# A change to a kernel

A Trainium2 kernel in Tile. Each change is traced through the code before it is run; then its result is given, and at the end why.

## The inputs

From the reference program:

~~~python
D_MODEL = 1024
BATCH = 1
SEQ = 1024
DEPTH = 1
DEC_BATCH = 8
DEC_SEQ = 4
PAST_LEN = 8192
PAGE_SIZE = 128
A_WIDTH = D_MODEL // 2
A_GROUPS = 4
A_GROUP_DIM = A_WIDTH // A_GROUPS
CHUNK = 128
B_HEADS = 8
HEAD_DIM = 64
B_WIDTH = B_HEADS * HEAD_DIM
KV_HEADS = 2
GQA = B_HEADS // KV_HEADS
BLOCK = 64
N_SELECT = 16
WINDOW = 512
CMP_HIDDEN = HEAD_DIM
N_KV_SLOTS = 6
N_PAGED_SLOTS = 4
QBLOCK = 128
D_FF = ((8 * D_MODEL // 3) + 127) // 128 * 128
CONV_W = 3
EPS = 1e-6
NEG = -1e30
FORCE_SCORE = 1e4
PAD_POS = -(2 ** 30)
KV_COLS = N_KV_SLOTS * KV_HEADS * HEAD_DIM
IN_COLS = 2 * A_WIDTH + B_WIDTH + KV_COLS + 3 * B_HEADS + 2 * D_MODEL
SPLIT_IDX = (2 * A_WIDTH, 2 * A_WIDTH + B_WIDTH, 2 * A_WIDTH + B_WIDTH + KV_COLS,
             2 * A_WIDTH + B_WIDTH + KV_COLS + 3 * B_HEADS)
kernel_name = "hybrid_gmlp_nsa_convffn_adaln_step"
~~~

The reference program's inputs, by name, type and shape:

~~~text
x_prompt: float32 [1, 1024, 1024]
x_sample: float32 [8, 4, 1024]
cache_kv: float32 [1, 640, 128, 4, 2, 64]
state_kv_win: float32 [1, 8, 512, 2, 2, 64]
state_ffn_conv: float32 [1, 8, 2, 5632]
page_table: int32 [8, 64]
c_prompt: float32 [1, 1024]
c_sample: float32 [8, 1024]
w_ada: float32 [1, 1024, 6144]
b_ada: float32 [1, 6144]
g_norm1: float32 [1, 1024]
w_in: float32 [1, 1024, 4376]
ln_v_g: float32 [1, 512]
ln_v_b: float32 [1, 512]
w_spatial: float32 [1, 4, 128, 128]
b_spatial: float32 [1, 4, 128]
cmp_pe: float32 [1, 2, 64, 64]
cmp_w1: float32 [1, 2, 64, 64, 64]
cmp_b1: float32 [1, 2, 64]
cmp_w2: float32 [1, 2, 64, 64]
cmp_b2: float32 [1, 2, 64]
w_branch_a: float32 [1, 512, 1024]
w_branch_b: float32 [1, 512, 1024]
w_out: float32 [1, 1024, 1024]
g_norm2: float32 [1, 1024]
w_up: float32 [1, 1024, 5632]
w_conv: float32 [1, 3, 5632]
b_conv: float32 [1, 5632]
w_down: float32 [1, 2816, 1024]
g_final: float32 [1024]
~~~

## The kernel

This version passes the check below. Parts that the changes do not touch are left out, as marked.

~~~python
from contextlib import ExitStack
import concourse.bass as bass
import concourse.tile as tile
from concourse import mybir
F32 = mybir.dt.float32
F32R = mybir.dt.float32r
BF = mybir.dt.bfloat16
I32 = mybir.dt.int32
AF = mybir.ActivationFunctionType
OP = mybir.AluOpType
AX = mybir.AxisListType
PSUM = bass.MemoryType.PSUM
R = 1056
NP = 1024
CH = ((0, 384), (384, 768), (768, 1056))
HR, HB = 528, 264
HQ = 304
# ... lines 18 to 20 left out
US = 2265
S2, S3 = 4, 2
EARLY = 8
TILES = (4, 5, 1, 6, 0, 7, 2, 3)
# ... lines 25 to 29 left out
class TP:
# ... lines 31 to 33 left out
    def __call__(self, shape, dt=F32, tag=None, bufs=None):
        TP.count += 1
        kw = {"name": f"t{TP.count}"}
        if tag is not None:
            kw["tag"] = tag
            kw["bufs"] = bufs
        return self.pool.tile(shape, dt, **kw)
    def release(self):
        self.pool.release()
def step_kernel(tc, A):
# ... lines 44 to 53 left out
    def behind(ins):
        queue = ExitStack()
        for i in ins:
            queue.enter_context(tc.issue_after(i.ins))
        return queue
    def new_pool(name, side=None):
        kw = {} if side is None else {"side": side}
        return TP(tc.alloc_tile_pool(name=name, bufs=1, reuse_waits="tile", **kw))
    dram = TP(tc.alloc_tile_pool(name="dram", bufs=1, space=bass.MemoryType.DRAM))
    def psum_pool(n):
        return TP(tc.alloc_tile_pool(name=f"psum{n}", bufs=1, reuse_waits="tile", space=PSUM))
    psum = psum_pool(0)
    def pA():
        return psum([128, 512], F32, "A", 4)
# ... lines 68 to 75 left out
    C = new_pool("consts")
    C2 = new_pool("consts2", "right")
    S = new_pool("slots")
    NS = 24
    def slot(dt=F32):
        return S([128, R], dt, "S", NS)
    ident = C([128, 128])
    pool.memset(ident, 1.0)
    pool.affine_select(out=ident, in_=ident, pattern=[[-1, 128]], compare_op=OP.is_equal,
                       fill=0.0, base=0, channel_multiplier=1)
    identb = C2([128, 128], BF)
# ... lines 87 to 89 left out
    maskb = C2([128, 256], BF)
    pool.memset(maskb, 0.0)
    pool.affine_select(out=maskb[:, 0:128], in_=maskb[:, 0:128], pattern=[[1, 128]],
                       compare_op=OP.is_gt, fill=NEG, base=0, channel_multiplier=-1)
    pool.affine_select(out=maskb[:, 128:256], in_=maskb[:, 128:256], pattern=[[-1, 128]],
                       compare_op=OP.is_ge, fill=NEG, base=0, channel_multiplier=1)
    rep = C2([128, 128])
    pool.memset(rep, 0.0)
    for kk in range(-3, 4):
        pool.affine_select(out=rep, in_=rep, pattern=[[-1, 128]], compare_op=OP.not_equal,
                           fill=1.0, base=32 * kk, channel_multiplier=1)
    cg4 = C2([128, 4])
# ... lines 102 to 104 left out
    cmp01 = C2([128, 8, 16], BF)
    pool.memset(cmp01, 1.0)
    pool.affine_select(out=cmp01, in_=cmp01, pattern=[[128, 8], [-64, 16]], compare_op=OP.is_ge,
                       fill=0.0, base=1 - 64, channel_multiplier=1)
    cmpadd = C2([128, 8, 16], BF)
    dve.tensor_scalar(cmpadd, cmp01, -1.0, -NEG, op0=OP.add, op1=OP.mult)
    tmpi = new_pool("ints", "right")
    pi = tmpi([128, 1], I32)
    pool.iota(pi, pattern=[[0, 1]], base=0, channel_multiplier=1)
    ci = tmpi([128, 128], I32)
    pool.iota(ci, pattern=[[1, 128]], base=0, channel_multiplier=0)
# ... lines 116 to 130 left out
    grp = C2([128, 128])
# ... lines 132 to 134 left out
    new_win = C2([128, 2, 32], BF)
# ... lines 136 to 140 left out
    new_sel = C2([128, 8, 32], BF)
# ... lines 142 to 146 left out
    old_win = C2([128, 4])
# ... lines 148 to 153 left out
    bt_sel = C2([128, 2, 128])
# ... lines 155 to 158 left out
    head01 = C2([128, 8])
    c_raw = col(0, 127)
    dve.tensor_scalar(head01, c_raw[:, 0:8], p_head, None, op0=OP.is_equal)
    tri32 = C2([128, 32])
# ... lines 163 to 166 left out
    tmpi.release()
    W = new_pool("weights", "right")
    wq, RAWS = sync, 4
    R1 = new_pool("r1", "right")
    R0 = new_pool("r0")
    hblk = R1([32, 2, 64])
    pool.memset(hblk, 1.0)
    pool.affine_select(out=hblk, in_=hblk, pattern=[[-16, 2], [0, 64]], compare_op=OP.is_ge,
                       fill=0.0, base=0, channel_multiplier=1)
    pool.affine_select(out=hblk, in_=hblk, pattern=[[16, 2], [0, 64]], compare_op=OP.is_ge,
                       fill=0.0, base=15, channel_multiplier=-1)
    cT = R0([128, 8, 9])
    sync.dma_start(cT, A["cT"])
    X = R0([128, 8, R])
    xs = [X[:, k] for k in range(8)]
    def x_load(c):
        a, b = CH[c]
# ... lines 184 to 187 left out
    bada = C2([128, 48])
# ... lines 189 to 191 left out
    sc = C2([128, 8, 32])
# ... lines 193 to 198 left out
    WP = 524
    def ada_load(ch, raw, per, queue):
        tiles = []
        for p0 in range(0, 8, per):
            t = raw()
            queue.dma_start(t, A["w_ada"][ch][:, p0 * 512:(p0 + per) * 512])
            tiles.append(t)
        return tiles
    def ada_chunk(ch, tiles, per, own, bank, bank2):
        ps = bank()
        for h in range(2):
            for g in range(4):
                k = 4 * h + g
                mm(ps[32 * g:32 * g + 32], sc[:, k], tiles[k // per][:, (k % per) * 512:(k % per + 1) * 512],
                   h == 0, h == 1)
        modev = own()
        yield act.copy(modev, ps)
# ... lines 216 to 254 left out
    def newton_rsqrt(v, n):
# ... lines 256 to 261 left out
        roots.append(dve.scalar_tensor_tensor(y, t, 1.5, y, op0=OP.add, op1=OP.mult))
# ... lines 263 to 270 left out
    def split(t, hi, lo):
        act.copy(hi, t)
        dve.tensor_tensor(lo, t, hi.bitcast(F32), op=OP.subtract)
    RB = R0([128, R])
    def x_stats(c):
        a, b = CH[c]
# ... lines 277 to 284 left out
    def x_mult(c):
        a, b = CH[c]
        for k in range(8):
            (pool if k % 3 == 2 else dve).tensor_tensor(xs[k][:, a:b], xs[k][:, a:b], RB[:, a:b], op=OP.mult)
    def wload(src, n):
        raw = W([128, WP], F32, "raw", RAWS)[:, 0:n]
        wq.dma_start(raw, src)
        hi = W([128, WP], F32R, "hi", 4)[:, 0:n]
        lo = W([128, WP], F32R, "lo", 4)[:, 0:n]
        split(raw, hi, lo)
        return hi, lo
    def rows_weights(ch):
        return [wload(A["w_rows"][ch][:, p0 * 262:(p0 + 2) * 262], 524) for p0 in range(0, 8, 2)]
    half = lambda: slot()[:, 0:1024]
    early = {ch: ada_load(ch, half, 2, sync) for ch in (0, 2, 1, 3)}
    wr = rows_weights(2)
    x_stats(0)
    for n, ch in enumerate((0, 2, 1, 3)):
        if n < 2:
            x_stats(n + 1)
        for _ in ada_chunk(ch, early[ch], 2, lambda: slot()[:, 0:512], pU, pT):
            pass
        if n == 1:
            with behind(roots[-1:]):
                for c in range(3):
                    x_mult(c)
    ptab = C2([8, 64], I32)
    act.dma_start(ptab, A["pt"])
    dve.tensor_scalar(ptab, ptab, 0, 639, op0=OP.max, op1=OP.min)
    w1s = [slot() for _ in range(4)]
# ... lines 315 to 318 left out
    w2 = C2([128, 2, 64])
# ... lines 320 to 322 left out
    b1 = C2([128, 1])
    act.dma_start(b1, A["b1"])
    b2k = C2([128, 1])
    for h in range(2):
        act.dma_start(b2k[64 * h:64 * h + 64], A["b2"][0:64])
    b2v = C2([128, 2, 64])
# ... lines 329 to 332 left out
    hh = [slot(F32R) for _ in range(8)]
    hl = [slot(F32R) for _ in range(8)]
    def h_tile(k, a, b):
# ... lines 336 to 345 left out
        hi = act.copy(hh[k][:, a:b], t)
        return hi, (pool if k % 3 == 2 else dve).tensor_tensor(hl[k][:, a:b], t, hh[k][:, a:b].bitcast(F32),
                                                                 op=OP.subtract)
    def weights_t(src, K):
        hi, lo = [], []
        for p0 in range(0, K, 4):
            n = min(4, K - p0)
            a, b = wload(src[:, p0 * 128:(p0 + n) * 128], n * 128)
            for i in range(n):
                hi.append(a[:, i * 128:(i + 1) * 128])
                lo.append(b[:, i * 128:(i + 1) * 128])
        return hi, lo
    def products(w, xh, xl, a, b, evac, behind=(), bank=pA):
        ps = bank()[:, 0:b - a]
        K = len(xh)
        for k in reversed(range(K)):
            with ExitStack() as queue:
                for step, ins in behind:
                    if K - 1 - k >= step:
# ... lines 365 to 369 left out
    def dense(src, K, xh, xl, evac, load_weights=weights_t):
        w = load_weights(src, K)
        for a, b in CH:
# ... lines 373 to 376 left out
    G = C2([128, 9, 24])
    vs_new = C2([128, 256])
    dve.memset(vs_new, 0.0)
    def rows(ch, steps=[(tt, k) for tt in range(9) for k in range(8)]):
        hi, lo = [], []
        for a, b in wr:
            for i in range(2):
                hi.append(a[:, i * 262:(i + 1) * 262])
                lo.append(b[:, i * 262:(i + 1) * 262])
        banks = {}
        for tt, k in steps:
            n = 128 if tt < 8 else 32
            c0 = tt * 128
            x0 = min(c0, R - 128)
            if k == 0:
                banks[tt] = pA()[:, 0:262]
            ps = banks[tt]
            mm(ps, hh[k][:, x0:x0 + 128], hi[k], k == 0, False)
            mm(ps, hh[k][:, x0:x0 + 128], lo[k], False, False)
            mm(ps, hl[k][:, x0:x0 + 128], hi[k], False, k == 7)
# ... lines 397 to 410 left out
            pool.dma_start(A["o_rows"][ch - 2][c0:c0 + n], rk)
# ... lines 412 to 422 left out
    KC, VC = slot(), slot()
# ... lines 424 to 427 left out
    b1t = C2([128, 1])
    pages, starts, freed = ([], [], []), [], {}
    def load_pages(items, after=None, share=(1, 4, 6), depth=2):
        for n in range(0, len(items), 4):
            i = items[n][2]
# ... lines 433 to 438 left out
                    ptab[i // 64:i // 64 + 1, i % 64:i % 64 + 4], engines=[kind],
                    min_val=0, max_val=639, skip_runtime_bounds_check_because="the table was clamped on chip")[1]
            with ExitStack() as order:
                if len(before) >= depth:
                    order.enter_context(tc.issue_after(before[-depth].ins))
                if own and after is not None:
                    order.enter_context(tc.issue_after(after.ins))
                rs = load()
            for (dst, src, _), r in zip(items[n:n + 4], rs):
                d = queue.dma_start(dst, src[bass.ds(r, 1)].rearrange("g p c -> p (g c)"))
            before.append(d)
            starts.append(d)
    hidden = []
    paged = {}
    def compress_load(n):
        b, half = n // 2, n % 2
# ... lines 455 to 461 stand in the diff
            compress_load(n)
        st, home = paged.pop(n)
        ps = pU()
        for d in range(32):
            for s in range(2):
                m = mm(ps[64 * s:64 * s + 64, 0:128], w1(d, s),
                       st[:, :, s * 128 + 4 * d:s * 128 + 4 * d + 4], d == 0, d == 31)
            if d == 0 and hidden:
                compress_end(m)
        return n, ps, home
    def compress_act(n, ps, home):
        g = small(128, "pa", 3).rearrange("p (h c) -> p h c", h=2) if n == 15 else PG([128, 2, 64], F32, "g", 1)
        freed[home] = act.activation(g.rearrange("p h n -> p n h"), ps[:, 0:128].rearrange("p (n h) -> p n h", h=2),
                                     AF.Gelu_apprx_tanh, bias=b1t)
        hidden.append((n, g))
    def compress_end(m=None, bank=None):
        n, g = hidden.pop()
        b, half = n // 2, n % 2
        q0 = 64 * half
        pt = (bank or (pT if n >= 14 else pU))()
        with behind([m] if m else []):
            for h in range(2):
                mm(pt[64 * h:64 * h + 64, 0:64], w2[:, 0], g[:, h], True, True)
            for h in range(2):
                mm(pt[q0:q0 + 64, 64 + 64 * h:128 + 64 * h], g[:, h], w2[:, 1], True, True)
        with tc.high_priority() if n >= 14 else ExitStack():
            dve.tensor_scalar(kc_of(b)[:, 64 * half:64 * half + 64], pt[:, 0:64], b2k, None, op0=OP.add)
# ... lines 489 to 494 left out
    for c in range(3):
        with behind(last):
            for k in range(8):
                last = h_tile(k, *CH[c])
        rows(2, [(tt, k) for h in (range(4), range(4, 8)) for tt in range(3 * c, 3 * c + 3) for k in h])
    R0.release()
    PG = new_pool("pages")
    with behind(last):
# ... lines 503 to 505 left out
    first = compress(0)
    kcb = C2([128, 2, 16])
    dve.memset(kcb, 0.0)
    vcb = C2([128, 4, 128])
    dve.memset(vcb, 0.0)
    ps = pU()
# ... lines 512 to 531 left out
    compress_act(*first)
    compress_load(1)
    R1.release()
    RV = new_pool("rv", "right")
    RV2 = new_pool("rv2", "right")
# ... lines 537 to 544 left out
    pool.affine_select(out=wsp, in_=wsp, pattern=[[0, 4], [1, 128]], compare_op=OP.is_ge,
                       fill=0.0, base=0, channel_multiplier=-1)
# ... lines 547 to 557 left out
    def step(n):
        compress_act(*compress(n))
        if n < 15:
            compress_load(n + 1)
    rows(0)
    wr = rows_weights(1)
    step(1)
    rows(1)
    step(2)
# ... lines 567 to 570 left out
        st = RV2([128, 6], F32, "bn", 2)[0:n]
        dve.bn_stats(st, vn[tt])
        dve.bn_aggr(mv[0:n, tt], st)
    vv = C2([128, 9])
# ... lines 575 to 587 left out
    sig_d = dram([16, 128, R])
    stored = []
    ya_d = dram([4, 128, R])
    for j in range(4):
        u = slot()
        dense(A["w_t"][j], 8, hh, hl,
# ... lines 594 to 604 left out
            else:
                mm(ps[:, 0:32], vn[8][:, 128 * j:128 * j + 128], wsps[:, j].rearrange("p b t -> p (b t)"), True, True)
                dve.tensor_tensor(tmp[:, 0:32].rearrange("p (b t) -> p b t", t=4),
                                  ps[:, 0:32].rearrange("p (b t) -> p b t", t=4),
                                  bsp[:, j, None, 0:4].to_broadcast([128, 8, 4]), op=OP.add)
            uc = u[:, 512 * s:512 * s + w]
            pool.tensor_tensor(uc, uc, tmp[:, 0:w], op=OP.mult)
        pool.dma_start(ya_d[j], u)
        if j % 2 == 0:
# ... lines 614 to 621 stand in the diff
    dve.memset(QB, 0.0)
    k_new = C2([128, 2, 32])
    GR = C2([128, 2, 3])
    GS = C2([128, 8])
    MB = C2([128, 8, 32])
    YCW = C2([128, 2, 128])
    def small(w, tag, bufs):
        return C2([128, w], F32, tag, bufs)
    def blocks(gr, bank):
        pt = bank()
        mm(pt[:, 0:24], bt_sel[0:32, gr], G[0:32, 8], True, True)
        gt = small(24, "sm24", 1).rearrange("p (a h) -> p a h", h=8)
        dve.tensor_tensor(gt, pt[:, 0:24].rearrange("p (b h) -> p b h", h=8),
                          head01[:, None, :].to_broadcast([128, 3, 8]), op=OP.mult)
        dve.tensor_reduce(GR[:, gr], gt, axis=AX.X, op=OP.add)
        g4 = small(4, "pg", 1)
        dve.tensor_scalar(g4, cg4, GR[:, gr, 1:2], None, op0=OP.mult)
        ps = bank()
        for i in range(4):
            b = 4 * gr + i
            mm(ps[32 * i:32 * i + 32, 0:128], QB[:, b].rearrange("p h t g -> p (h t g)"), kc_of(b), True, True)
        nm = small(1, "ps", 3)
        dve.tensor_reduce(nm, ps[:, 0:128], axis=AX.X, op=OP.max, negate=True)
        p = small(128, "pa", 3)
        su = small(1, "ps", 3)
        act.activation(p, ps[:, 0:128], AF.Exp, bias=nm, accum_out=su)
        r = small(1, "ps", 3)
# ... lines 649 to 651 left out
        yield US * 6
# ... lines 653 to 657 left out
        MA = small(128, "pa", 3)
# ... lines 659 to 661 left out
        m8 = small(8, "m8", 2)
        dve.max(m8, wk)
        dve.match_replace(wk, m8, wk, -1.0)
        m8 = small(8, "m8", 2)
# ... lines 666 to 671 left out
        pct = small(128, "pa", 3)
        act.copy(pct, pt[:, 0:128])
        yield US * 8
# ... lines 675 to 682 left out
            mm(po[32 * i:32 * i + 32, 0:128], pct[:, 32 * i:32 * i + 32], vc_of(4 * gr + i), True, True)
        oc = small(128, "pa", 3)
        dve.tensor_scalar(oc, po[:, 0:128], GR[:, gr, 0:1], None, op0=OP.mult)
        yield US * 2.5
        pt = bank()
        mm(pt[:, 0:128], oc, ident, True, True)
        dve.tensor_copy(YCW[:, gr], pt[:, 0:128])
    first_blocks = blocks(0, pU)
    quarter = lambda ts, k0, c: [tuple(t[:, c:c + HQ] for t in (hh[k], hl[k])) for k in range(k0, k0 + 4)]
# ... lines 692 to 710 stand in the diff
        dve.tensor_tensor(f1, f0, h11, op=OP.add)
        dve.tensor_tensor(f1, f1, l11, op=OP.add)
        parts_into(f1, *T2[k])
        pool.tensor_tensor(e, h21, f1, op=OP.subtract)
        pool.tensor_tensor(e, e, l21, op=OP.add)
# ... lines 716 to 722 stand in the diff
            pool.tensor_tensor(d, l12, l11, op=OP.subtract)
            dve.tensor_tensor(g, h12, h11, op=OP.subtract)
# ... lines 725 to 731 stand in the diff
        for k in range(4):
            hi, lo = x[k]
            mm(ps, w[0][k], hi, first and k == 0, False, not (first and last))
# ... lines 735 to 749 stand in the diff
        add = lambda o, x, y: dve.tensor_tensor(o, x, y, op=OP.add)
        s1, s2 = sum_tile(0), sum_tile(1)
        pool.tensor_tensor(s1, a21, a22, op=OP.add)
        pool.tensor_tensor(s2, s1, a11, op=OP.subtract)
        w = weight_parts(a11)
        quarter_products(w, rest[0:4], plain[0], True, False)
        quarter_products(w, B11, X, True, True)
        act.copy(g[:, first], X)
        w = weight_parts(a12)
        quarter_products(w, rest[4:8], plain[0], False, True)
        quarter_products(w, B21, X, False, True)
# ... lines 761 to 773 stand in the diff
        s3, s4 = a21, a12
        pool.tensor_tensor(s3, a11, a21, op=OP.subtract)
        pool.tensor_tensor(s4, a12, s2, op=OP.subtract)
        yield
        if closing:
            w = weight_parts(a22)
            quarter_products(w, rest[4:8], plain[1], False, True)
            ev(g[:, third], plain[1])
            Y = pA()[:, 0:HQ]
            quarter_products(w, T4, Y, True, True)
            quarter_products(weight_parts(s1), B12, Z, True, True)
            ev(g[:, second], Z)
            quarter_products(weight_parts(s4), B22, Z, False, True)
            ev(t[:, second], Z)
            w = weight_parts(s2), weight_parts(s3)
            quarter_products(w[0], T2, S, True, True)
            for o in (t, g):
                add(o[:, second], g[:, first], o[:, second])
            add(t[:, second], S, t[:, second])
            quarter_products(w[1], T3, S, False, True)
            add(g[:, first], Y, g[:, first])
            add(g[:, second], S, g[:, second])
# ... lines 796 to 804 stand in the diff
        add(g[:, second], Z, g[:, second])
        w = weight_parts(a22)
# ... lines 807 to 815 stand in the diff
        yield t, g
    def gate(o, x):
        act.activation(o, x, AF.Tanh, scale=0.5)
    def scaled(o, x):
        act.mul(o, x, 0.125)
    def copied(o, x):
        if o is not x:
            act.copy(o, x)
    def query(j, q):
        for h in range(2):
            dve.tensor_copy(QB[64 * h:64 * h + 64, :, h, :, j],
                            q[64 * h:64 * h + 64, NP:R].rearrange("p (b t) -> p b t", t=4))
        pool.dma_start(q_d[j], q)
    def merge_gate(j, sg):
        dve.tensor_scalar(sg, sg, 0.5, 0.5, op0=OP.mult, op1=OP.add)
        stored.append(pool.dma_start(sig_d[j], sg))
    kr_of = []
    def key(j, kr):
        kr_of.append(kr)
        dve.tensor_copy(k_new[:, j], kr[:, NP:R])
        pool.dma_start(A["o_k"][j], kr)
# ... lines 837 to 865 stand in the diff
    KH, KL = [], []
    def key_tiles(j):
        k0, k1 = slot(F32R), slot(F32R)
        l0, l1 = slot(F32R), KX([128, NP], F32R) if j else slot(F32R)
        f = kr_of[j][:, 0:NP]
        for h, k, l in ((0, k0, l0), (1, k1, l1)):
            own, other = slice(64 * h, 64 * h + 64), slice(64 - 64 * h, 128 - 64 * h)
            act.copy(k[own, 0:NP], f[own])
# ... lines 874 to 876 left out
        KH.append((k0, k1))
        KL.append((l0, l1))
    def queries(i, l, qf=None):
        c0 = 128 * i
        qs = slot(F32R)
        if qf is None:
            dve.tensor_copy(qs[0:1, 0:1], l[0:1, 0:1].bitcast(F32))
        for j in range(4):
            q = qf[:, 128 * j:128 * j + 128] if qf is not None else qt[j][:, c0:c0 + 128]
            for h in range(2):
                own, other = slice(64 * h, 64 * h + 64), slice(64 - 64 * h, 128 - 64 * h)
                c = (4 * h + j) * 128
                act.copy(qs[own, c:c + 128], q[own])
                dve.tensor_tensor(qs[other, c:c + 128], q[own], qs[own, c:c + 128].bitcast(F32), op=OP.subtract)
        return qs
    qf = slot()[:, 0:512]
    sync.dma_start(qf.rearrange("p (j c) -> p j c", j=4),
                   q_d[:, :, 128 * TILES[0]:128 * TILES[0] + 128].rearrange("j p c -> p j c"))
    q_first = queries(TILES[0], None, qf)
    key_tiles(0)
    compress_act(*compress(15))
    PG.release()
    TR.release()
    W.release()
    KX = new_pool("kx", "right")
    R3 = new_pool("r3", "right")
    key_tiles(1)
    qt = [slot() for _ in range(4)]
    for j in range(4):
        sync.dma_start(qt[j], q_d[j])
    VV = [slot(), slot()]
    for i in range(2):
        sync.dma_start(VV[i][:, 0:1024].rearrange("p (k c) -> p k c", c=256),
                       A["o_rows"][1][512 * i:512 * i + 512].rearrange("(k p) c -> p k c", p=128))
    psum.release()
    psum = psum_pool(1)
    R3S = new_pool("r3s")
    uses = []
    def page_buffer():
        n = len(uses)
        uses.append(None)
        assert n < 4 or uses[n - 4] is not None
        st = R3S([128, 4, 4, 256], F32, f"st{n % 4}", 1)
        return n, st, uses[n - 4] if n >= 4 else None
    YS = R3([128, 8, 32])
    near = {}
    def near_scores(gr):
        use, st, _ = page_buffer()
        st = st.rearrange("p a b c -> p (a b c)")
# ... lines 926 to 930 left out
        ps = pM()
# ... lines 932 to 960 left out
    def near_values(gr):
# ... lines 962 to 970 left out
        yield US * 2.5
# ... lines 972 to 981 left out
        use, st, after = page_buffer()
# ... lines 983 to 992 left out
        ps = pM()
# ... lines 994 to 1012 left out
    def sel_values(n, use, st, pst):
# ... lines 1014 to 1023 left out
        sel_state[b][2].append(o)
    def sel_merge(b):
# ... lines 1026 to 1030 left out
        yield US * 3
# ... lines 1032 to 1041 left out
        yield US * 4.5
# ... lines 1043 to 1051 left out
        yield US * 5
# ... lines 1053 to 1056 left out
    def ada_late():
        ch = next(ada_next)
        use, st, _ = page_buffer()
        st = st.rearrange("p a b c -> p (a b c)")
# ... lines 1061 to 1063 left out
        uses[use] = next(part)
        return part
    def v_of(kt, branch, h):
        c0 = (kt % 4) * 256 + branch * 128 + 64 * h
        return VV[kt // 4][:, c0:c0 + 64]
    tile_of = {}
    def qtile(i):
        tile_of[i] = [q_first if i == TILES[0] else queries(i, KL[1][0]), None]
        yield US * 0
        c0 = 128 * i
        ps = pM()
        for j in range(4):
            q = qf[:, 128 * j:128 * j + 128] if i == TILES[0] else qt[j][:, c0:c0 + 128]
# ... lines 1077 to 1092 left out
        yield US * 7
# ... lines 1094 to 1098 left out
    units = [(i, j) for i in TILES for j in range(4)]
    state = {}
    def span_of(i, branch):
        first = max(0, i - 4) if branch else 0
        return first, i + 1 - first
    def scores(n, branch, heads):
# ... lines 1105 to 1107 left out
        first, nk = span_of(i, branch)
        ps = pD()
        L = 128 * nk
        w = L if len(heads) == 2 else L // 2
        for c in range(2):
            h = heads[c % len(heads)]
            hd = 4 * h + j
            k0 = 128 * first + (0 if len(heads) == 2 else c * w)
# ... lines 1116 to 1124 left out
        P = slot()
# ... lines 1126 to 1143 left out
    def turn(n):
# ... lines 1145 to 1159 left out
        groups, rest = [], []
        for branch in range(2):
            nk = span_of(i, branch)[1]
            for k in range(0, nk, 4):
                w = min(4, nk - k)
                for h in range(2):
                    if w < 3:
                        rest.append((branch, h, k, w))
                    else:
                        groups.append([(branch, h, k, w)])
        while rest:
            take = []
            while rest and sum(p[3] for p in take) + rest[0][3] <= 4:
                take.append(rest.pop(0))
            groups.append(take)
# ... lines 1175 to 1183 left out
    def values(n):
# ... lines 1185 to 1192 left out
        for branch in range(2):
            first, nk = span_of(i, branch)
            for k in range(nk):
                for h in range(2):
                    mm(po[64 * h:64 * h + 64, 128 + 128 * branch:256 + 128 * branch], v_of(first + k, branch, h),
# ... lines 1198 to 1201 left out
        pool.tensor_tensor(qt[j][:, 128 * i:128 * i + 128], o[:, 0:128], o[:, 128:256], op=OP.add)
    pending = []
    def later(steps, wait):
        pending.append([spent[0] + wait, steps])
    def advance(p):
        wait = next(p[1], None)
# ... lines 1208 to 1215 left out
    def deal():
        nonlocal m
        one_more()
        if begin is not None and m < 33 and spent[0] >= max(begin + m * every, turned_at[0] + US * 1.2 if m else 0):
# ... lines 1220 to 1223 left out
    held, turned, turned_at = {}, {}, [0]
    def sel_step(m):
        if m:
# ... lines 1227 to 1230 left out
            if m % 4 == 0:
                later(sel_merge(m // 4 - 1), US * 2.5)
        if m < 32:
            held[m] = sel_scores(m)
            turned_at[0] = float("inf")
            def turning():
                turned[m] = sel_turn(m, held[m][2])
                turned_at[0] = spent[0]
                yield from ()
            later(turning(), US * 3)
    UNIT, SEL = 1504, 6400
    every = UNIT * sum(i + 2 + min(i + 1, 5) for i, _ in units[2:]) // 32 + SEL
    begin, m = None, 0
    ya, ah, al = [], [], []
    def ya_load():
        for i in (0, 2):
            use, st, _ = page_buffer()
            st = st.rearrange("p a b c -> p (a b c)")[:, 0:2 * R].rearrange("p (j r) -> p j r", r=R)
# ... lines 1249 to 1251 left out
        use, st, _ = page_buffer()
        st = st.rearrange("p a b c -> p (a b c)").rearrange("p (m c) -> p m c", c=512)
        sync.dma_start(st, A["w_ba"].rearrange("m p c -> p m c"))
        return st
    def ya_split(j):
        a, l = slot(F32R), slot(F32R)
        split(ya[j], a, l)
        ah.append(a)
        al.append(l)
    def near_turning(gr):
        near_turn(gr)
        yield from ()
    def step(n):
        nonlocal begin, wba
        ds, gs = attend(n), turn(n - 1)
        if n % 4 == 2 and n + 2 < len(units):
            later(qtile(units[n + 2][0]), 0)
        if ds:
            deal()
            ds.pop(0)()
        deal()
        if n >= 2:
            while tile_of[units[n - 2][0]][1] is None:
                hurry()
            values(n - 2)
        if gs:
            norm(n - 1)
        if n == 2:
            begin = spent[0]
        if n in (2, 6):
            near_scores(n // 4)
            later(near_turning(n // 4), US * 4.5)
        if n in (3, 7):
            later(near_values(n // 4), 0)
            one_more()
        rounds = max((len(gs) + 1) // 2, len(ds), 1)
        if n % 4 == 1 and n < 32:
            later(ada_late(), US * 2.5)
        if n >= len(units):
            for j in range(4)[2 * (n - len(units)):2 * (n - len(units)) + 2]:
                ya_split(j)
        for r in range(rounds):
            for _ in range(2):
                deal()
                if gs:
                    gs.pop(0)()
            deal()
            if ds:
                ds.pop(0)()
        if n == 0:
            while hidden:
                hurry()
            later(blocks(1, pM), 0)
        if n == len(units) - 1:
            wba = ya_load()
    wba = None
    with tc.manual_schedule(engines={mybir.EngineType.PE}):
        later(qtile(TILES[0]), 0)
        one_more()
# ... lines 1311 to 1317 stand in the diff
            m += 1
            sel_step(m - 1)
        ma = []
        def branch_a(m, bank):
            w = slot(F32R)
            split(wba[:, m], w[:, 0:512], w[:, 512:1024])
            w = [[w[:, c + 128 * k:c + 128 * k + 128] for k in range(4)] for c in (0, 512)]
            t = slot()
            dve.tensor_copy(t[0:1, 0:1], al[3].bitcast(F32)[0:1, R - 1:R])
            sync.dma_start(t, sig_d[m])
            for a, b in CH:
# ... lines 1329 to 1332 left out
            ma.append(t)
# ... lines 1334 to 1337 left out
    psum.release()
    psum = psum_pool(2)
    for gr in range(2):
        for j in range(4):
            for h in range(2):
                own = slice(64 * h, 64 * h + 64)
                dve.tensor_tensor(
                    qt[j][own, NP + 16 * gr:NP + 16 * gr + 16].rearrange("p (b t) -> p b t", t=4),
# ... lines 1346 to 1348 left out
    for m in range(3, 8):
        branch_a(m, pA)
    R3S.release()
    R3.release()
    KX.release()
    C2.release()
    W = new_pool("weights3", "right")
    def raw_load(src, late=lambda t: t):
        t = late(W([128, 512], F32, "raw", 6))[:, 0:src.shape[1]]
        sync.dma_start(t, src)
        return t
    def weights(src, K, late=lambda t: t):
        w = [], []
        for k in range(0, K, 4):
            hi, lo = parts(raw_load(src[:, 128 * k:128 * min(k + 4, K)], late))
            w[0].extend(hi)
            w[1].extend(lo)
        return w
    def parts(x):
        n = x.shape[1]
        hi, lo = (W([128, 512], F32R, tag, 4)[:, 0:n] for tag in ("hi", "lo"))
        split(x, hi, lo)
        return [[t[:, c:c + 128] for c in range(0, n, 128)] for t in (hi, lo)]
    N2 = new_pool("n2")
    R4 = new_pool("r4")
    for j in range(4):
        a, l = slot(F32R), slot(F32R)
        split(qt[j], a, l)
        yh.append(a)
        yl.append(l)
    mh = [R4([128, R], F32R) for _ in range(8)]
    ml = [R4([128, R], F32R) for _ in range(8)]
    late = []
    for m in range(8):
        t = slot()
        dve.tensor_copy(t[0:1, 0:1], yl[3].bitcast(F32)[0:1, R - 1:R])
        sync.dma_start(t, sig_d[8 + m])
        def evac(a, b, ps, t=t, m=m):
            ins = dve.tensor_tensor(t[:, a:b], t[:, a:b], ps, op=OP.mult)
            pool.tensor_tensor(t[:, a:b], ma[m][:, a:b], t[:, a:b], op=OP.add)
            late.append(lambda: split(t[:, a:b], mh[m][:, a:b], ml[m][:, a:b]))
# ... lines 1390 to 1395 left out
    def residual(x, f, gate, a, b, ps, base):
        e = min(b, NP)
        dve.scalar_tensor_tensor(x[:, a:e], ps[:, 0:e - a], gate[:, f, 0:1], base[:, a:e], op0=OP.mult, op1=OP.add)
        if b > NP:
            t = C([128, 8, 4], F32, "rt", 2)
            dve.tensor_tensor(t, ps[:, NP - a:R - a].rearrange("p (b t) -> p b t", t=4),
                              gate[:, f, 1:9, None].to_broadcast([128, 8, 4]), op=OP.mult)
            dve.tensor_tensor(x[:, NP:R].rearrange("p (b t) -> p b t", t=4),
                              base[:, NP:R].rearrange("p (b t) -> p b t", t=4), t, op=OP.add)
# ... lines 1405 to 1415 left out
    x1 = [slot() for _ in range(8)]
    x1_d = dram([8, 128, R])
# ... lines 1418 to 1420 left out
    hr = [slot() for _ in range(8)]
    BS = [slot(F32R) for _ in range(8)]
# ... lines 1423 to 1430 left out
    for a, b in CH:
# ... lines 1432 to 1444 left out
    R4.release()
    N2.release()
    R5 = new_pool("r5")
    T2, T3, T1 = ([R5([128, R], F32R) for _ in range(4)] for _ in range(3))
    R5B = new_pool("r5b")
# ... lines 1450 to 1453 left out
    ff_d = dram([22, 128, R])
    copied = []
    def half_products(w, x, banks, behind=(), start=True):
        steps = list(behind)
        for c in range(2):
            with ExitStack() as queue:
                for step, ins in behind:
                    if c >= step:
                        queue.enter_context(tc.issue_after(ins.ins))
                for k in range(4):
                    hi, lo = (x[k][:, HR * i + HB * c:HR * i + HB * c + HB] for i in range(2))
                    ps = banks[c][:, 0:HB]
                    mm(ps, w[0][k], hi, start and k == 0, False, not start)
                    mm(ps, w[0][k], lo, False, False, not start)
                    mm(ps, w[1][k], hi, False, k == 3, not start)
# ... lines 1469 to 1474 left out
    def pieces(up, half):
        if half == 0:
# ... lines 1477 to 1481 left out
    def conv(n, up):
        us = up[:, 1026:RU].rearrange("p (b t) -> p b t", t=6)
        copied.append(pool.tensor_copy(cout[:, n, 0:2], up[:, 1024:1026]))
# ... lines 1485 to 1491 left out
    def first_products(j, behind=()):
        t = slot()
        X = [pA(), pA()]
        for i in range(2):
            half_products([w[4 * i:4 * i + 4] for w in early[j]], BS[4 * i:4 * i + 4], X,
                          behind[1:] if i else behind[0:1], not i)
# ... lines 1498 to 1500 left out
    def pair_weights(j):
        a11, a12, a21, a22 = (raw_load(A["w_up"][n][:, c:c + 512]) for n in (j, 22 + j) for c in (0, 512))
# ... lines 1503 to 1505 left out
        t0, t1 = (R5B([128, RU], F32, "acc", 2) if j == 0 else slot() for _ in range(2))
        s1, s2, s3, s4 = t0[:, 0:512], t0[:, 512:1024], t1[:, 0:512], t1[:, 512:1024]
        def add_up():
            eng = pool if j else dve
            eng.tensor_tensor(s1, a21, a22, op=OP.add)
            eng.tensor_tensor(s2, s1, a11, op=OP.subtract)
            eng.tensor_tensor(s3, a11, a21, op=OP.subtract)
            eng.tensor_tensor(s4, a12, s2, op=OP.subtract)
        if j:
            add_up()
        return cst, (a11, a12, a22), (s1, s2, s3, s4), add_up
    def pair(j, cst, raws, sums, add_up, begun=None):
        (a11, a12, a22), (s1, s2, s3, s4) = raws, sums
# ... lines 1519 to 1524 left out
        def add(up, half, banks, other):
            for o, c, c0, n in pieces(up, half):
                dve.tensor_tensor(o, by4(banks[c][:, c0:c0 + n], n), other(c, c0, n), op=OP.add)
# ... lines 1528 to 1531 left out
        S, Z = [pT(), pT()], [pU(), pU()]
        if begun is None:
            X = [pA(), pA()]
# ... lines 1535 to 1538 left out
            product(s2, T2, S)
            add(ua, 1, S, p1)
# ... lines 1541 to 1543 left out
            product(s3, T3, S, False)
            add(ug, 1, S, p1)
            product(s1, T1, Z)
            add(ug, 1, Z, half_of(ug))
            product(a22, T4, S, False)
            add(ug, 0, S, p1)
# ... lines 1550 to 1552 left out
        else:
            p1, u3 = part_of(begun, 0), part_of(begun, HR)
            act.copy(ua[:, 2:2 + HR], begun[:, HR:R])
            product(s2, T2, S)
            add(ua, 1, S, p1)
            if j:
                product(s1, T1, Z)
                product(s3, T3, S, False)
                other = p1
            else:
                S, Z = Z, S
                product(s3, T3, S)
                other = half_of(ua)
            for c, c0, n in [(c, c0, n) for _, c, c0, n in pieces(ua, 1)]:
                dve.tensor_tensor(u3(c, c0, n), by4(S[c][:, c0:c0 + n], n), other(c, c0, n), op=OP.add)
            if j == 0:
                Z = [pT(), pT()]
                product(s1, T1, Z)
            add(ug, 1, Z, u3)
            X = [pA(), pA()]
            product(a22, T4, X)
# ... lines 1574 to 1582 left out
        pool.tensor_tensor(a[:, NP:R].rearrange("p (b t) -> p b t", t=4), sa, sg, op=OP.mult)
        pool.dma_start(ff_d[j], a[:, 0:R])
# ... lines 1585 to 1590 left out
    b2 = lambda k: hr[k][:, HR:R]
    T4, B22, F = [], [], []
    def turned(x, t):
        act.copy(t[:, 0:HR], x)
        dve.tensor_tensor(t[:, HR:R], x, t[:, 0:HR].bitcast(F32), op=OP.subtract)
        return t
    def sums_of(k):
        h2_tile(k, *done)
        h2_tile(4 + k, *done)
        f = slot()
        F.append((f[:, 0:HR], f[:, HR:R]))
        dve.tensor_tensor(F[k][0], b2(4 + k), b2(k), op=OP.subtract)
        dve.tensor_tensor(F[k][1], F[k][0], b1(k), op=OP.add)
        turned(F[k][1], T2[k])
    loaded = [pair_weights(0)]
    begun = [first_products(0, [(1, m1), (0, m1), (1, m2)])]
    sums_of(0)
    with behind(last_root):
        loaded[0][3]()
    begun.append(first_products(1, [(0, m2), (0, m2), (0, m2)]))
    sums_of(1)
    early.append(weights(A["w_up"][2], 8))
    sums_of(2)
    begun.append(first_products(2))
    early.append(weights(A["w_up"][3], 8))
    sums_of(3)
    begun.append(first_products(3))
# ... lines 1618 to 1622 left out
    for k in range(4):
        dve.tensor_tensor(b1(4 + k), b1(4 + k), F[k][1], op=OP.subtract)
        T4.append(turned(b1(4 + k), slot(F32R)))
    for k in range(4):
        B22.append(turned(b2(4 + k), slot(F32R)))
    for n, j in enumerate(PAIRS):
        end = pair(j, *(pair_weights(j) if j else loaded[0]), begun[j] if j < len(begun) else None)
# ... lines 1630 to 1638 left out
    def ff_pair(c):
        (a, b), k0 = CH[c], len(ff[c])
        w = b - a
        for k in (k0, k0 + 1):
            home = (0 if k < 6 else 1, 2 if k < 6 else 0 if k < 16 else 1, 0 if k < 6 else 1 if k < 16 else 2)[c]
            t = R6([128, 768], F32R, "ff", 16) if home == 1 else R6B([128, 768], F32R, "ff", 6) if home else slot(F32R)
            hi, lo = t[:, 0:w], t[:, 384:384 + w]
            sync.dma_start(lo.bitcast(F32), ff_d[k][:, a:b])
            split(lo.bitcast(F32), hi, lo)
            ff[c].append((hi, lo))
    def down_weights(m, k0, n):
        wd[m].extend(zip(*weights(A["w_down"][m][:, 128 * k0:128 * (k0 + n)], n, late)))
    def down(m, f, ps, k0, k1, behind=()):
        for k in range(k0, k1):
            with ExitStack() as queue:
                for step, ins in behind:
                    if k >= step:
# ... lines 1656 to 1659 left out
    def y_tile(m, rb, a, b, row=None):
        if m in YP[a == CH[2][0]]:
# ... lines 1662 to 1664 left out
        (act if m % 2 and a == CH[2][0] else sync).dma_start(A["o_y"][m][:, a:b], x1[m][:, a:b])
# ... lines 1666 to 1670 left out
    R5B.release()
    R5.release()
    N2 = new_pool("n2", "right")
    R6 = new_pool("r6")
    R6B = new_pool("r6b")
    x1 = [slot() for _ in range(8)]
    done = None
    for n, (a, b) in enumerate(CH):
# ... lines 1679 to 1683 left out
        banks = {}
        for m in range(8):
            banks[m] = pA()[:, 0:b - a]
            if n == 0 and m < 2:
                continue
            if n == 0 and m == 2:
                for k in range(0, 22, 4):
# ... lines 1691 to 1693 left out
                    for i in range(3):
                        down(i, ff[n], banks[i], k, min(k + 4, 22))
# ... lines 1696 to 1701 left out
            else:
# ... lines 1703 to 1705 left out
                down(m, ff[n], banks[m], 0, 22, () if not done else ((12, m1),) if m == 0 else ((2, m2),))
            for i in range(3) if n == 0 and m == 2 else (m,):
                residual(x1[i], i, gate2, a, b, banks.pop(i), x1[i])
# ... lines 1709 to 1731 left out
    R6B.release()
    R6.release()
    N2.release()
    S.release()
    W.release()
    C.release()
    psum.release()
    dram.release()
def layouts(np, i):
    f = {}
    c = np.ascontiguousarray
    f["xT"] = np.concatenate([i["x_prompt"][0], i["x_sample"].reshape(32, 1024)], 0).T.reshape(8, 128, R)
# ... lines 1744 to 1751 left out
    def stat(a):
        K, M = a.shape
# ... lines 1754 to 1757 left out
    for n in range(4):
        a = np.concatenate([data[n], g[:, 6 * n:6 * n + 6]], 1)
        rows.append(a.reshape(8, 128, 262).transpose(1, 0, 2).reshape(128, 8 * 262))
# ... lines 1761 to 1784 left out
    return {k: c(a) for k, a in f.items()}
_OUTS = {
    "o_y": (8, 128, R), "o_rows": (2, R, 256), "o_k": (2, 128, R), "o_wsk": (8, 128, 512), "o_wsv": (8, 512, 128),
    "o_vch": (32, 512), "o_conv": (128, 44, 18),
}
def kernel(**inputs):
# ... lines 1791 to 1793 left out
    arrays = layouts(np, {k: np.asarray(v) for k, v in inputs.items()})
    nc = bacc.Bacc("TRN2", target_bir_lowering=False, num_devices=1)
    args = {}
    for k, a in arrays.items():
        args[k] = nc.dram_tensor(k, a.shape, mybir.dt.from_np(a.dtype), kind="ExternalInput").ap()
    for k, s in _OUTS.items():
# ... lines 1800 to 1803 left out
    y = r["o_y"].reshape(1024, R).T
    rows, kt = r["o_rows"], r["o_k"]
    ksel, kwin = kt[0].T, kt[1].T
    kv = np.stack([rows[0][:, 0:128], rows[0][:, 128:256], ksel, rows[1][:, 0:128]], 1).reshape(R, 4, 2, 64)
    win = np.stack([kwin, rows[1][:, 128:256]], 1).reshape(R, 2, 2, 64)
# ... lines 1809 to 1815 left out
~~~

## The check

Each version is built for the chip and then run in the instruction-level simulator with its race detector on. The run must end, and the outputs must be finite and agree with the reference within bounds. A version can fail by a data race, a semaphore race, a deadlock, NaN or inf, wrong values, a read of memory that it has not written, or a refusal by the build. The simulator fills memory that was never written with NaN and refuses most reads of bytes that still belong to an earlier tile. Tile gives a tile its slot at its first write; tiles of one tag take their slots in the order in which the code first writes them, while other ready work may be reordered; a deadlock over slots is found when the kernel is built.

## Change 1, to the kernel above

~~~diff
--- before.py
+++ after.py
@@ -455,7 +455,7 @@
         home = "a"
         st = PG([128, 32, 256], F32, "st", 1)
         load_pages([(st[:, i], A["pcmp"], b * 64 + half * 32 + i) for i in range(32)], freed.get(home),
-                   (1, 4, 6) if n < 4 else ())
+                   (1, 4, 6) if n < 4 else (1,))
         paged[n] = st, home
     def compress(n):
         if n not in paged:
@@ -614,8 +614,6 @@
             step(3 + j // 2)
     RV2.release()
     RV.release()
-    W.release()
-    W = new_pool("weights2", "right")
     TR = new_pool("tr", "right")
     q_d = dram([4, 128, R])
     QB = C2([128, 8, 2, 4, 4])
@@ -692,19 +690,16 @@
     B11, B12, B21, B22 = quarter(hh, 0, 0), quarter(hh, 0, HQ), quarter(hh, 4, 0), quarter(hh, 4, HQ)
     T2, T3, T4 = ([(TR([128, HQ], F32R), TR([128, HQ], F32R)) for _ in range(4)] for _ in range(3))
     f32 = lambda x: (x[0].bitcast(F32), x[1].bitcast(F32))
-    homes = [0]
-    def out_tile():
-        homes[0] += 1
-        return TR([128, R], F32, "o", 1) if homes[0] % 3 == 0 else slot()
-    def sum_tile(i):
-        return TR([128, 512], F32, f"sum{i}", 1)
+    sums = slot()
+    sum_tile = lambda i: sums[:, 512 * i:512 * i + 512]
     def parts_into(x, hi, lo):
         act.copy(hi, x)
         dve.tensor_tensor(lo, x, hi.bitcast(F32), op=OP.subtract)
-    def sums_of(k, e):
+    def sums_of(k):
         (h11, l11), (h12, l12), (h21, l21), (h22, l22) = (f32(x[k]) for x in (B11, B12, B21, B22))
-        t = TR([128, R], F32, "o", 1)
+        t = slot()
         f0, f1, d = (t[:, HQ * i:HQ * i + HQ] for i in range(3))
+        e = sum_tile(k % 2)[:, 0:HQ]
         pool.tensor_tensor(d, l22, l12, op=OP.subtract)
         dve.tensor_tensor(f0, h22, h12, op=OP.subtract)
         dve.tensor_tensor(f0, f0, d, op=OP.add)
@@ -716,7 +711,7 @@
         parts_into(f0, *T3[k])
         parts_into(e, *T4[k])
     def last_sums():
-        t = TR([128, R], F32, "o", 1)
+        t = slot()
         for k in range(4):
             (h11, l11), (h12, l12) = (f32(x[k]) for x in (B11, B12))
             g, d = (t[:, c:c + HQ] for c in ((0, HQ), (HQ, 2 * HQ))[k % 2][0:1] + (2 * HQ,))
@@ -725,7 +720,7 @@
             dve.tensor_tensor(g, g, d, op=OP.add)
             parts_into(g, *B12[k])
     def weight_parts(x):
-        hi, lo = (W([128, 512], F32R, tag, 3) for tag in ("hi", "lo"))
+        hi, lo = (W([128, WP], F32R, tag, 4)[:, 0:512] for tag in ("hi", "lo"))
         split(x, hi, lo)
         return [[t[:, c:c + 128] for c in range(0, 512, 128)] for t in (hi, lo)]
     def quarter_products(w, x, ps, first, last):
@@ -735,15 +730,29 @@
             mm(ps, w[0][k], lo, False, False, not (first and last))
             mm(ps, w[1][k], hi, False, last and k == 3, not (first and last))
     rest = [tuple(t[:, 2 * HQ:R] for t in (hh[k], hl[k])) for k in range(8)]
-    def pair_load(m, n):
+    def raw_weights(items):
         raws = []
-        for j, c in ((m, 0), (n, 0), (n, 512), (m, 512)):
-            raws.append(W([128, 512], F32, "raw", 4))
+        for j, c in items:
+            raws.append(W([128, WP], F32, "raw", RAWS)[:, 0:512])
             pool.dma_start(raws[-1], A["w_t"][j][:, c:c + 512])
         return raws
-    def pair(raws, ev, opening=False, closing=False):
+    def pair_load(m, n):
+        return raw_weights(((m, 0), (n, 0), (n, 512), (m, 512)))
+    def plain_output(raws, ev, between):
+        out = slot()
+        banks = [pA()[:, 0:b - a] for a, b in CH]
+        for half in range(2):
+            w = weight_parts(raws[half])
+            for (a, b), ps in zip(CH, banks):
+                x = [(hh[k][:, a:b], hl[k][:, a:b]) for k in range(4 * half, 4 * half + 4)]
+                quarter_products(w, x, ps, half == 0, half == 1)
+                if half:
+                    ev(out[:, a:b], ps)
+            between(half)
+        return out
+    def pair(raws, ev, closing=False):
         a11, a21, a22, a12 = raws
-        g, t = out_tile(), out_tile()
+        g, t = slot(), slot()
         first, second, third = slice(0, HQ), slice(HQ, 2 * HQ), slice(2 * HQ, R)
         plain = [pA()[:, 0:R - 2 * HQ] for _ in range(2)]
         X, S, Z = pA()[:, 0:HQ], pT()[:, 0:HQ], pT()[:, 0:HQ]
@@ -761,13 +770,9 @@
         ev(t[:, third], plain[0])
         ev(t[:, first], X)
         yield t, g
-        if opening or closing:
+        if closing:
             quarter_products(weight_parts(a21), rest[0:4], plain[1], True, False)
-        if opening:
-            quarter_products(weight_parts(a22), rest[4:8], plain[1], False, True)
-            ev(g[:, third], plain[1])
-            yield
-        if not (opening or closing):
+        else:
             quarter_products(weight_parts(s2), T2, S, True, True)
             add(t[:, second], S, g[:, first])
             quarter_products(weight_parts(a21), rest[0:4], plain[1], True, False)
@@ -796,9 +801,6 @@
             add(g[:, first], S, g[:, first])
             yield t, g
             return
-        if opening:
-            quarter_products(weight_parts(s2), T2, S, True, True)
-            add(t[:, second], S, g[:, first])
         quarter_products(weight_parts(s3), T3, S, False, True)
         add(g[:, second], S, g[:, first])
         quarter_products(weight_parts(s1), B12, Z, True, True)
@@ -807,9 +809,8 @@
         quarter_products(w, T4, S, False, True)
         add(g[:, first], S, g[:, first])
         ev(g[:, 0:2 * HQ], g[:, 0:2 * HQ])
-        if not opening:
-            quarter_products(w, rest[4:8], plain[1], False, True)
-            ev(g[:, third], plain[1])
+        quarter_products(w, rest[4:8], plain[1], False, True)
+        ev(g[:, third], plain[1])
         quarter_products(weight_parts(s4), B22, Z, False, True)
         add(t[:, second], Z, t[:, second])
         ev(t[:, second], t[:, second])
@@ -837,29 +838,29 @@
         if j == 1:
             for b in range(8):
                 pool.dma_start(A["o_wsk"][b][:, 508:512], kr[:, NP + 4 * b:NP + 4 * b + 4])
-    n = 5
-    PAIR = [(4, 5), (6, 7)] + [(10 + 2 * i, 11 + 2 * i) for i in range(8)] + [(9, 8)]
+    plain_raws = raw_weights(((4, 0), (4, 512), (5, 0), (5, 512)))
+    query(0, plain_output(plain_raws[0:2], scaled, lambda half: sums_of(half)))
+    step(5)
+    query(1, plain_output(plain_raws[2:4], scaled, lambda half: sums_of(2 + half)))
+    last_sums()
+    PAIR = [(6, 7)] + [(10 + 2 * i, 11 + 2 * i) for i in range(8)] + [(9, 8)]
     raws = pair_load(*PAIR[0])
-    for i in range(11):
-        fn, ev, base = ((query, scaled, 4) if i < 2 else (merge_gate, gate, 10) if i < 10 else
+    for i in range(10):
+        fn, ev, base = ((query, scaled, 4) if i < 1 else (merge_gate, gate, 10) if i < 9 else
                         (key, lambda o, x: act.copy(o, x), 8))
-        work = pair(raws, ev, i == 0, i == 10)
-        tiles = next(work)
+        work = pair(raws, ev, i == 9)
+        next(work)
+        if 0 < i < 9:
+            step(6 + i)
+        next(work)
         if i == 0:
-            for k in range(4):
-                sums_of(k, tiles[k % 2][:, HQ:2 * HQ])
-            next(work)
-            last_sums()
-        if i < 10:
-            step(n)
-            n += 1
-        next(work)
-        if i < 10:
+            step(6)
+        if i < 9:
             raws = pair_load(*PAIR[i + 1])
         out = next(work)
         for x, j in sorted(zip(out, PAIR[i]), key=lambda p: p[1]):
             fn(j - base, x)
-        if i in (5, 6, 7, 8):
+        if i in (4, 5, 6, 7):
             next(first_blocks, None)
     for b in range(8):
         pool.dma_start(A["o_wsv"][b][508:512], vs_new[4 * b:4 * b + 4, 128:256])
@@ -1311,7 +1312,7 @@
         def ending():
             compress_end(None, pM)
             yield from ()
-        later(ending(), US)
+        later(ending(), US * 6)
         for n in range(len(units) + AHEAD):
             step(n)
         while m < 33:
~~~

### Trace

1. The hunks in order.
- `compress_load`: the last argument for n >= 4 becomes `(1,)` instead of `()`. It affects which page loads carry an ordering edge.
- `W.release()` and `weights2` go. The first `W` (tags raw, hi, lo, 4 buffers each of 524 columns) now lives under `TR`.
- `out_tile` and the TR tags "o", "sum0" and "sum1" go. `sums = slot()` holds both sum tiles. `sums_of(k)` and `last_sums` take `t = slot()`.
- `weight_parts` takes W tiles of width WP, 4 buffers.
- `raw_weights` and `plain_output` are new, using 3 banks of tag "A" and one slot.
- `pair` loses `opening`, and `g, t = slot(), slot()`.
- Driver: tiles 4 and 5 are made by `plain_output`, and ten pairs follow with steps renumbered.
- `ending()` is delayed by `US * 6`.

2. Pool order on the right side. The stack was C2, W, RV, RV2, and before that R1 above W. `RV2.release()` and `RV.release()` leave C2, W, and `TR` goes above W. At the end `TR.release()` comes before `W.release()`, so the nesting holds.

3. Space per partition. The first W is 12 x 2112 = 25344 bytes (524 x 4 = 2096, padded to a multiple of 32), and weights2 was (4+3+3) x 2048 = 20480, so W grows by 4864. TR loses 4224 + 2048 + 2048 = 8320. The sum is 3456 bytes smaller. No shortage arises here.

4. Does every compression step still run once? The branch loop has run `step(3)` and `step(4)` at j = 0 and 2. Now `step(5)` is explicit, i = 0 gives `step(6)`, i = 1 gives `step(7)`, and i = 8 gives `step(14)`, which loads 15. `compress(15)` comes later. The count is complete.

5. Do the generator's yields match? A non-closing pair yields `t, g`, then a bare yield after s4, then `t, g` at the end. The driver calls `next` three times. For i = 9 the closing branch yields a third time before `return`. They match. `PAIR` has 10 entries, and `raws = pair_load(*PAIR[i + 1])` stops at i = 8.

6. Does `plain_output` cover all columns and accumulate properly? The banks hold 384, 384 and 288 columns, each within the 512 fp32 that the Trainium skill's PSUM page gives a bank. Half 0 passes first = True, half 1 last = True, with k = 0..3 each. Each group has its own bank. The tag "A" has 4 banks and 3 are held. `raws[half]` is columns 0:512 and then 512:1024, matching k 0..3 and 4..7. The values are right.

7. Is B12 intact when used? `last_sums` overwrites B12 in place, in `hh` and `hl`. Both `plain_output` calls precede it in the code and read the old values. `sums_of` 0..3 are also before it. `rest` covers 608:1056, which B12 (304:608) does not touch. This closes through program order of the tracked reads and writes.

8. Now the slots. `S` gives tag "S" `NS = 24` buffers. Which tiles hold one when the pairs start?
- `w1s = [slot() for _ in range(4)]`: `mm(..., w1(d, s), ...)` reads the weights in every `compress`, up to `compress(15)` after the pair loop. With 32 values of d, two of s and 64 columns, that is 4096 columns, or four tiles of 1024. 4 slots.
- `hh` and `hl`: 8 + 8 slots, read by B11..B22 and `rest` up to the last pair. 16 slots.
- `KC, VC = slot(), slot()`: `compress_end` writes `kc_of(b)` through n = 15, and block work reads them later. 2 slots.
The total is 22, leaving 2. The u tiles of the branch loop are finished through `pool.dma_start(ya_d[j], u)`.

9. Did the old code fit in 2? `out_tile` returned slot, slot, TR, slot, slot, TR, and the sum tiles and `sums_of` scratch were in TR. The first pair took both free slots, and later pairs mixed a slot with "o". So 22 + 2 = 24, which agrees with NS.

10. The plain tiles under the new count. `sums_of(0)` first writes `t` through `d` (23rd), then `e` in `sums` (24th). `out` is first written in half 1 and takes the buffer of the finished `t`. `sums_of(1)` then needs a buffer while `sums` and `out` hold both. Can it get one? `out` is last read by `query(0, ...)`: copies to QB and a DMA to `q_d`. Neither depends on the waiting `t`, and neither is the first write of an S tile, so they may be scheduled ahead of it. `out` can be released, so this stage has a way forward.

11. The first pair, i = 0. `sums` is one tile. `sum_tile(i)` returns slices of it, and every pair does `s1, s2 = sum_tile(0), sum_tile(1)` and writes `pool.tensor_tensor(s1, a21, a22, ...)`. Its last accessor is in pair i = 9, so its buffer is held from `sums_of(0)` to there. Held: 22 + 1 = 23. One buffer remains for `g` and `t`.

12. Can `g` and `t` share that buffer in turn? `act.copy(g[:, first], X)` writes g. `ev(t[:, first], X)` and `ev(t[:, third], plain[0])` write t. Later `add(t[:, second], S, g[:, first])` reads g while writing t, and `add(g[:, first], S, g[:, first])` accesses g again after t exists. So g cannot be released before t's first write, and that write needs a 25th buffer.

13. Could another holder free up by reordering? `w1s`, `KC` and `VC` wait for `compress(15)`. Its pages and `freed` edge sit behind earlier steps, but even if it ran early, the S order matters for `hh`, `hl` and `sums`: those are read by pairs 1 to 9, whose own `g` and `t` are first written after this `t`. For `w1s`, `compress(15)` is coded after the loop, its output is the small "pa" tile, and the use of weights alone asks for no S tile. Does it depend on pair work? The DMA page loads take no data from the pairs, though hoisting all of steps 7 to 15 would mean moving work ahead past nine pairs. The in-order bank rotation must be considered: `pU` is a tag of its own, while `compress_end` for n >= 14 takes `pT`, which pair 0's `S` and `Z` also take. `compress_end` is called inside `compress(15)` for n = 14, between its first and later matmuls. It needs pT after all the `pT()` tiles of pairs 0 to 9, so this `compress_end` cannot precede them. The `w1s` tiles whose last reads are d > 0 stay held through that queue edge (`behind([m])` orders compress_end after m), and KC also waits for n = 15. The d = 0 read lies in only one of the tiles, and PE order around the remaining reads is the only freedom. Relying on it would require all nine later compressions to run inside pair 0.

14. Bank tags, operands and the delay of `ending()` bring nothing earlier. All new SBUF operands are fp32 or F32R on act, dve and pool, and no pool instruction touches PSUM.

15. Weighing: the extra persistent `sums` slot makes 22 + 3 = 25 claims on 24 buffers in the first pair. The expected first failure is a cycle over slots when the kernel is built. The remaining doubt is the hidden bodies around `w1` and the scheduler's reach in hoisting the compressions.

Verdict before the run: it deadlocks (chance of passing: 14 in 100).

### Result

The version deadlocked.

~~~text
DeadlockException: Deadlock detected!
Tile t3131_23522 (needed by I-23523, InstMemset from kernel.py::242) is waiting for a slot of tag 'rs' of pool 'consts' (bufs=3); all of that tag's slots are held by t2043_15789, t2112_16174, t2189_16583.
Tile t453_3947 (needed by I-4012, InstActivation from kernel.py::821) is waiting for a slot of tag 'S' of pool 'slots' (bufs=24); all of that tag's slots are held by t143_546, t144_547, t145_548, t146_549, t154_573, t155_574, t156_575, t157_576, t158_577, t159_578, t160_579, t161_580, t162_581, t163_582, t164_583, t165_584, t166_585, t167_586, t168_587, t169_588, t172_592, t173_593, t418_3493, t452_3946.
Tile t502_4607 (needed by I-4608, InstDMACopy from kernel.py::737) is waiting for a slot of tag 'raw' of pool 'weights' (bufs=4); all of that tag's slots are held by t471_4228, t472_4230, t473_4232, t474_4234.
Tile t498_4572 (needed by I-4574, InstTensorCopy from kernel.py::272) is waiting for a slot of tag 'hi' of pool 'weights' (bufs=4); all of that tag's slots are held by t475_4236, t479_4270, t481_4301, t492_4363.
Tile t629_5996 (needed by I-6006, InstDMACopy from kernel.py::448) is waiting for a slot of tag 'st' of pool 'pages' (bufs=1); all of that tag's slots are held by t590_5598.
If the tiles on a line above must be live at the same time, raise bufs= for their tag or give some of them another tag.
  line 1802, in kernel: with tile.TileContext(nc, schedule_with_timeline_sim=True) as tc:
~~~

## Trying a fix

Steps 11 and 12 found this: the last two holders of tag 'S' are likely `sums` (t418_3493) and `g` (t452_3946), and t453_3947 is `t`. The sums need per-pair buffers outside 'S'; `weights` already has them, whereas `TR` would have to grow.

~~~diff
--- before.py
+++ after.py
@@ -691,6 +691,5 @@
     T2, T3, T4 = ([(TR([128, HQ], F32R), TR([128, HQ], F32R)) for _ in range(4)] for _ in range(3))
     f32 = lambda x: (x[0].bitcast(F32), x[1].bitcast(F32))
-    sums = slot()
-    sum_tile = lambda i: sums[:, 512 * i:512 * i + 512]
+    sum_tile = lambda i: W([128, WP], F32, ("hi", "lo")[i], 4)[:, 0:512]
     def parts_into(x, hi, lo):
         act.copy(hi, x)
~~~

Tag 'S' then holds 22 lasting tiles plus `g` and `t`, exactly 24, and no SBUF is added. Each pair's `s1` takes one 'hi' buffer and `s2` one 'lo' buffer, leaving three for split weights, as in the version before the change. At most two splits are held together, so no cycle is expected. A second fault may hide in the outputs now sharing two slots or in the page-load edge `(1,)`. Chance of passing: 70 in 100.

The patched version passed the check.

The run confirms that, with the sums taken from `W`, the slots suffice and the outputs pass; the version was not run on a chip. It cures the fault. It gives up one of the four 'hi' and one of the four 'lo' buffers while a sum lives, so fewer weight splits can be held ahead. The saving of SBUF stays. No other printed place needs the same mend.

## Why change 1 failed

The deciding rule is that a tile holds its slot from its first write to its last access, over all its slices. The check's text gives the first write, and the message shows the slots still held. Before the change, the sum tiles and the tile `t` of `sums_of` lived in `TR`, while `e` was a slice of the first pair's output tiles, so no scratch tile of tag 'S' outlived a pair.

On a chip. The build stops while the instructions are being ordered, so no program exists and nothing reaches a chip.

The trace in hindsight. Steps 8, 11 and 12 decided it. Step 9 is false in "later pairs mixed a slot with "o"": with `homes[0] % 3 == 0`, calls 7 and 8, those of the fourth pair, both return `slot()`, so every third pair took two slots. Step 9 also puts all the `sums_of` scratch in TR, but `e` was `tiles[k % 2][:, HQ:2 * HQ]`, a slice of the first pair's slots. Step 13 counts nine later compressions, 7 to 15; `step(6)` too is coded after the first write of `t`, so there are ten. Its claim that `behind([m])` keeps the `w1s` tiles held is also false: that edge orders `compress_end` after the d = 0 matmul and puts nothing in front of the reads with d > 0. The finding depends on none of these. Step 8's column count for `w1` and step 13's place of the d = 0 read rested on left-out lines. The first result settles the doubt in step 13: no hoisting of the compressions freed `w1s`. The patched version needed no change to them.

To carry over. When a change moves scratch from its own tag into a shared slot tag, count the tiles of that tag alive at the tightest point, giving each a life from first write to last access. One tile sliced into long-lived scratch holds its slot across every later iteration that uses it.
